# A change to a kernel

A Trainium2 kernel in Tile. Each change is traced through the code before it is run; then its result is given, and at the end why.

## The inputs

From the reference program:

~~~python
D_MODEL = 1024
BATCH = 1
SEQ = 256
DEPTH = 1
GLA_HEADS = 4
GLA_DK = 64
GLA_DV = 128
GLA_LOWRANK = 16
GLA_TAU = 16.0
GLA_CHUNK = 64
MOBA_HEADS = 8
MOBA_DH = 64
MOBA_BLOCK = 256
MOBA_TOPK = 3
MOBA_QCHUNK = 128
REL_BUCKETS = 32
REL_MAX_DIST = 128
MEM_LEN = 256
MEM_HEADS = 4
MEM_DH = 128
N_GROUPS = 4
EXPERTS_PER_GROUP = 8
N_EXPERTS = N_GROUPS * EXPERTS_PER_GROUP
TOPK_IN_GROUP = 2
D_EXPERT = 512
MOE_BLOCK = 128
EPS = 1e-6
GLA_QK = GLA_HEADS * GLA_DK
GLA_V = GLA_HEADS * GLA_DV
MOBA_W = MOBA_HEADS * MOBA_DH
MEM_W = MEM_HEADS * MEM_DH
IN_SPLITS = (GLA_QK, GLA_QK, GLA_V, GLA_V, GLA_LOWRANK, MOBA_W, MOBA_W, MOBA_W, D_MODEL, D_MODEL)
D_IN = sum(IN_SPLITS)
SPLIT_POINTS = tuple(sum(IN_SPLITS[:i + 1]) for i in range(len(IN_SPLITS) - 1))
DEPTH_2 = 2
DIFF_HEADS = 4
DIFF_HEAD_DIM = 64
DIFF_WIDTH = DIFF_HEADS * 2 * DIFF_HEAD_DIM
SB_HEADS = 8
SB_HEAD_DIM = 64
SB_WIDTH = SB_HEADS * SB_HEAD_DIM
IN_COLS = 3 * DIFF_WIDTH + 3 * SB_WIDTH + 2 * D_MODEL
def setup_inputs(seed=0):
    out = dict(first_inputs(seed))
    for name, value in second_inputs(seed + 1).items():
        if name != "x":
            out[name + "_2"] = value
    return out
def setup_inputs(seed=0):
    import zlib
    import numpy as np
    out = dict(_drawn_inputs(seed))
    spreads = {}
    factors = {'g_mem': 4.167,
     'g_cross': 3.888,
     'b_gate_2': 8.0,
     'diff_subln_2': 4.814,
     'norm_ffn_2': 3.074,
     'norm_final_2': 8.043,
     'g_moe': 3.242,
     'b_router_group': 8.0,
     'b_router_expert': 3.523}
    for name, (base, spread) in spreads.items():
        noise = np.random.default_rng([zlib.crc32(name.encode()), seed]).standard_normal(out[name].shape)
        drawn = base * np.exp(spread * noise) if base else spread * noise
        out[name] = __import__('jax').numpy.asarray(drawn.astype(out[name].dtype))
    for name, factor in factors.items():
        out[name] = (out[name] * factor).astype(out[name].dtype)
    return out
~~~

## The kernel

This version passes the check below. Parts that the changes do not touch are left out, as marked.

~~~python
import collections
import functools
import itertools
import math
from contextlib import ExitStack
import numpy as np
import concourse.bass as bass
import concourse.tile as tile
from concourse import mybir
from concourse._compat import with_exitstack
F32 = mybir.dt.float32
F32R = mybir.dt.float32r
# ... lines 13 to 16 left out
P = 128
T = 256
NT = T // P
D = 1024
KD = D // P
KC = 2
RAW = 4
MOE_RAW = 16
LAG = 3
PAST = 16
OVER = 9
GAINS = 8
SECOND = 7
SHARES = 8
WARM = 3
# ... lines 32 to 37 stand in the diff
BUCKET_FROM = [16, 19, 21, 24, 27, 31, 35, 40, 46, 52, 59, 67, 77, 87, 99, 113]
def _bucket(d):
    return d if d < 16 else 16 + sum(d >= b for b in BUCKET_FROM) - 1
def make_consts():
    i = np.arange(P)
    s, c = i[:, None], i[None, :]
    f = np.float32
    cols = {}
    cols["ident"] = (s == c).astype(f)
    cols["tri16"] = ((s <= c) & (s // 64 == c // 64)).astype(f) / f(16.0)
    cols["nlincl"] = -(s >= c).astype(f)
    cols["nones"] = -np.ones((P, P), f)
# ... lines 50 to 59 left out
    cols["order"] = np.broadcast_to(np.arange(32, dtype=f), (P, 32))
# ... lines 61 to 74 left out
    where, at = {}, 0
# ... lines 76 to 80 left out
GROUPS = (("ident", "ones", "before", "comb", "slots", "index", "down_from", "order"), ("tri16", "bucket"),
          ("cos", "sin", "cneg", "kltq", "nlincl", "nones"))
CONSTS, WHERE = make_consts()
@with_exitstack
def forward(ctx: ExitStack, tc: tile.TileContext, a: dict, out: bass.AP, dbg=None, upto=99):
    nc = tc.nc
    mm = nc.tensor.matmul
    const = ctx.enter_context(tc.tile_pool(name="const", bufs=1))
    big = ctx.enter_context(tc.tile_pool(name="big", bufs=1))
# ... lines 90 to 93 left out
    gbp = ctx.enter_context(tc.tile_pool(name="gbp", bufs=1))
    sml = ctx.enter_context(tc.tile_pool(name="sml", bufs=3))
    psm = ctx.enter_context(tc.tile_pool(name="psm", bufs=4, space=bass.MemoryType.PSUM))
    pst = ctx.enter_context(tc.tile_pool(name="pst", bufs=2, space=bass.MemoryType.PSUM))
    psa = ctx.enter_context(tc.tile_pool(name="psa", bufs=2, space=bass.MemoryType.PSUM))
    dram = ctx.enter_context(tc.tile_pool(name="dram", bufs=1, space=bass.MemoryType.DRAM))
    def new(pool, shape, dt=F32, name="t", **kw):
        return pool.tile(shape, dt, name=name, tag=name, **kw)
    def bcast_rows(ap, n=P):
        return bass.AP(tensor=ap.tensor, offset=ap.offset, ap=[[0, n]] + [list(x) for x in ap.ap])
    x = new(big, [P, NT, D], name="x")
# ... lines 105 to 115 left out
    ident = cst("ident")
    mhalf = new(const, [P, 8], name="mhalf")
    nc.vector.memset(mhalf, -0.5)
    def rstd_of(ss, n, dim, name):
        v = new(sml, [P, 8], name="v_" + name)
        nc.vector.tensor_scalar(v[:, :n], ss, 1.0 / dim, EPS, op0=ALU.mult, op1=ALU.add)
# ... lines 122 to 124 left out
    def gain(ap, pool=gbp, eng=nc.sync):
        g = new(pool, [P, D], name="gain")
        eng.dma_start(out=g, in_=bcast_rows(ap))
        return g
    def split(pool, shape, name):
        return new(pool, shape, F32R, name=name + "h"), new(pool, shape, F32R, name=name + "l")
    def free(ins):
        return ins
    def pe_only(ins):
        return keep(ins)
    def transpose_split(src, hi, lo, t, nk, scale=None, order=free):
# ... lines 136 to 142 stand in the diff
            order(nc.vector.tensor_sub(l, ps[:, :nk], h.bitcast(F32)))
        else:
            nc.scalar.activation(h, ps[:, :nk], AF.Copy, scale=scale)
            nc.vector.scalar_tensor_tensor(l, ps[:, :nk], scale, h.bitcast(F32), op0=ALU.mult, op1=ALU.subtract)
    def new_h(pool=big, pre="h"):
        return [split(pool, [P, 4, T], pre + n) for n in "AB"]
    def slices(*halves):
        return [(h[0][:, k], h[1][:, k]) for h in halves for k in range(h[0].shape[1])]
    class Norm:
        def __init__(self, g, pool=big, pre="h"):
            self.g, self.h = g, new_h(pool, pre)
            self.ss = new(sml, [P, 2, NT], name="ss" + pre)
        def feed(self, src, t, half, lag=0):
            hs = slice(half * 512, half * 512 + 512)
            xg = new(tmp, [P, 512], name="xg")
            nc.vector.tensor_mul(xg, src, self.g[:, hs])
            if lag:
                soon(lag, lambda: transpose_split(xg, *self.h[half], t, 4, order=pe_only))
            else:
                transpose_split(xg, *self.h[half], t, 4)
            sq = new(tmp, [P, 512], name="sq", bufs=1)
            nc.scalar.activation(sq, src, AF.Square, accum_out=self.ss[:, half, t:t + 1])
        def feed_later(self, *v):
            self.feed(*v, lag=FEED)
        def done(self):
            s2 = new(sml, [P, NT], name="s2")
            nc.vector.tensor_add(s2, self.ss[:, 0], self.ss[:, 1])
            self.r = rstd_of(s2, NT, D, "n")
            self.xs = slices(*self.h)
            return self
        def scale(self, t):
            return self.r[:, t:t + 1]
    def norm_rows(src, g, out):
        ss = new(sml, [P, 1], name="ss")
        nc.scalar.activation(out, src, AF.Square, accum_out=ss)
        r = rstd_of(ss, 1, D, "n")
        nc.vector.scalar_tensor_tensor(out, src, r[:, 0:1], g, op0=ALU.mult, op1=ALU.mult)
    def scaled(dst, src, r, eng):
        if eng == "s":
            nc.scalar.activation(dst, src, AF.Copy, scale=r)
        else:
            nc.vector.tensor_scalar(dst, src, r, None, op0=ALU.mult)
    def keep(ins):
        return tc.keep_in_program_order(ins)
# ... lines 187 to 189 left out
    def load(parts, kc, n, pool=wraw, tag="raw"):
        raw = chunk(pool, tag, kc, n)
        at = 0
        for src in parts:
            w = src.shape[1]
            nc.sync.dma_start(out=raw[:, :kc, at:at + w], in_=src.rearrange("(k p) n -> p k n", p=P))
            at += w
        return raw
    def high(raw, kc, n, order=free):
        h = chunk(whi, "wh", kc, n, F32R)
        order(nc.scalar.activation(h[:, :kc], raw[:, :kc], AF.Copy))
        return h
    def low(raw, h, kc, n, order=free, eng=nc.vector):
        l = chunk(wlo, "wl", kc, n, F32R)
        order(eng.tensor_sub(l[:, :kc], raw[:, :kc], h[:, :kc].bitcast(F32)))
        return l
    def halves(raw, kc, n, *order):
        h = high(raw, kc, n, *order)
# ... lines 208 to 221 stand in the diff
        step = KC if n == 512 else nk
        chunks = [(k0, min(step, nk - k0)) for k0 in range(0, nk, step)]
        def go(t, k0, kc, wh, wl):
            for i, (part, ww) in enumerate(((0, wh), (1, wh), (0, wl))):
                for k in range(kc):
                    order(mm(ps[t][:, :n], xs[k0 + k][part][:, t * P:(t + 1) * P], ww[:, k, :n],
                             start=(k0 == 0 and i == 0 and k == 0), stop=(k0 + kc == nk and i == 2 and k == kc - 1)))
                    passed()
        held = []
        for c, (k0, kc) in enumerate(chunks):
            ww = wload([p[k0 * P:(k0 + kc) * P, :] for p in parts], kc, n)
            if c < len(chunks) - tail:
                for t in range(NT):
                    go(t, k0, kc, *ww)
            else:
                held.append((k0, kc, *ww))
        if loaded:
            loaded()
        for t in range(NT):
            for c in held:
                go(t, *c)
            evac(t, ps[t])
    def add_to_x(xs, W, then=None, loaded=None, order=free):
        for half in range(2):
            hs = slice(half * 512, (half + 1) * 512)
            def evac(t, ps):
                nc.vector.tensor_add(x[:, t, hs], x[:, t, hs], ps)
                if then:
                    then(x[:, t, hs], t, half)
            dense(xs, [W[:, hs]], 512, evac, 3 if half else 1, loaded if half else None, order)
    def dump(name, ap):
        if dbg is not None and name in dbg:
            nc.sync.dma_start(out=dbg[name], in_=ap)
    gmix = gain(a["g_mix"][0], eng=nc.gpsimd)
    nc.scalar.preload_act_table_set("natural_log_exp_and_others")
    n1 = Norm(gmix)
    for t in range(NT):
        for half in range(2):
            n1.feed(x[:, t, half * 512:half * 512 + 512], t, half)
    n1.done()
    w_in = a["w_in"][0]
    mix = ExitStack()
    mp = mix.enter_context(tc.tile_pool(name="mixp", bufs=1))
# ... lines 265 to 270 left out
    pt = new(psa, [P, 512], name="at")
    for i, (part, ww) in enumerate(((0, wah), (1, wah), (0, wa_l))):
        for k in range(KD):
            mm(pt[:, 0:T], ww[:, k], n1.xs[k][part], start=(i == 0 and k == 0), stop=(i == 2 and k == KD - 1))
    alT = new(mp, [16, T], name="alT")
    nc.vector.tensor_copy(alT, pt[0:16, 0:T])
    pl = new(psa, [P, NT, 256], name="at")
    la = new(mp, [P, NT, 256], name="la")
    for t in range(NT):
        mm(pl[:, t], alT[:, t * P:(t + 1) * P], wal, start=True, stop=True)
        nc.vector.scalar_tensor_tensor(la[:, t], pl[:, t], n1.scale(t), bal, op0=ALU.mult, op1=ALU.add)
    az = new(mp, [P, 512], name="th", bufs=2).rearrange("p (t n) -> p t n", t=NT)
    nc.scalar.activation(az, la, AF.Abs)
    nc.scalar.activation(az, az, AF.Exp, scale=-1.0)
    nc.scalar.activation(az, az, AF.Ln, bias=1.0)
    nc.vector.scalar_tensor_tensor(la, la, 0.0, az, op0=ALU.min, op1=ALU.subtract)
    pbt = new(psa, [P, 2, T], name="at")
# ... lines 288 to 291 left out
    nc.scalar.activation(bT, pbt.rearrange("p j (n c) -> p (j n) c", c=64), AF.Copy)
# ... lines 293 to 297 left out
    nc.scalar.activation(eqp, d1, AF.Exp)
    nc.scalar.activation(d1, d1, AF.Exp, scale=-1.0)
    nc.scalar.activation(d2, d2, AF.Exp, scale=-1.0)
    nc.scalar.activation(bT, bT, AF.Exp)
# ... lines 302 to 304 left out
    def evac(t, pp):
        qk = new(tmp, [P, 512], name="rows")
        scaled(qk, pp, n1.scale(t), "s")
        ps = new(pst, [P, 4, P], name="tp")
        for k in range(4):
            nc.tensor.transpose(ps[:, k, :], qk[:, k * P:(k + 1) * P], ident)
        ts = slice(t * P, (t + 1) * P)
        nc.vector.scalar_tensor_tensor(qe[:, :, ts], ps[:, 0:2], 0.125, qe[:, :, ts], op0=ALU.mult, op1=ALU.mult)
        nc.vector.tensor_mul(ke[:, :, ts], ke[:, :, ts], ps[:, 2:4])
        nc.vector.scalar_tensor_tensor(qi[:, :, ts], ps[:, 0:2], 0.125, qi[:, :, ts], op0=ALU.mult, op1=ALU.mult)
        nc.vector.tensor_mul(kd[:, :, ts], kd[:, :, ts], ps[:, 2:4])
    dense(n1.xs, [w_in[:, 0:512]], 512, evac)
# ... lines 317 to 321 left out
    pb = new(psa, [P, 512], name="at")
    mm(pb[0:8, 0:384], rbaug, cst("bucket")[0:33], start=True, stop=True)
    brow = new(tmp, [P, 512], name="rows")[0:8, 0:384]
# ... lines 325 to 329 left out
    bias = new(mp, [P, 8, 384], name="bias")
    for off, cols in ((127, slice(0, 256)), (255, slice(256, 384))):
        skew = bass.AP(tensor=rdram.tensor, offset=rdram.offset + off,
                       ap=[[8 * 384 - 1, P], [384, 8], [1, cols.stop - cols.start]])
        nc.gpsimd.dma_start(out=bias[:, :, cols], in_=skew)
# ... lines 335 to 337 left out
    pk = new(pst, [P, NT, 2, P], name="tp")
    for t in range(NT):
        for j in range(2):
            nc.tensor.transpose(pk[:, t, j], kd[:, j, t * P:(t + 1) * P], ident)
    nc.scalar.activation(kds, pk, AF.Copy)
    attm = new(mp, [P, 2, 2, NT, P], name="attm")
    nc.gpsimd.memset(attm, 0.0)
    for hh in range(2):
        ps = new(psa, [P, 2, NT, P], name="at")
        for j in range(2):
            for t in range(NT):
                ts = slice(t * P, (t + 1) * P)
# ... lines 350 to 354 left out
    def rows_into(dst, nrm):
        return lambda t, ps: scaled(dst[:, t], ps, nrm.scale(t), "sv"[t])
    dense(n1.xs, [w_in[:, 512:1024]], 512, rows_into(vg, n1))
    st = new(mp, [P, 3, 2, 2, P], name="st")
    nc.gpsimd.memset(st, 0.0)
    for n in range(3):
        t, c2 = n // 2, n % 2
        rows = slice(c2 * 64, (c2 + 1) * 64)
        ps = new(psa, [P, 2, 256], name="at")
        for j in range(2):
            mm(ps[:, j], kds[rows, t, j], vg[rows, t, j * 256:(j + 1) * 256], start=True, stop=True)
        for j in range(2):
            for hh in range(2):
                hr = slice(hh * 64, (hh + 1) * 64)
                src = ps[hr, j, hh * P:(hh + 1) * P]
                if n == 0:
                    nc.vector.tensor_copy(st[hr, 0, j, hh], src)
# ... lines 372 to 388 stand in the diff
    og = new(mp, [P, NT, 512], name="og")
    for t in range(NT):
        po = new(psa, [P, 4, P], name="at")
        for h in range(4):
            j, hh = h // 2, h % 2
            mm(po[:, h], attm[:, hh, j, t], vg[:, t, h * P:(h + 1) * P], start=True, stop=False, skip_group_check=True)
            for c2 in range(2):
# ... lines 396 to 398 left out
                mm(po[c2 * 64:(c2 + 1) * 64, h], qi[:, j, n * 64:(n + 1) * 64], st[:, n - 1, j, hh],
                   start=False, stop=True, skip_group_check=True)
        sq = new(tmp, [P, 512], name="sq", bufs=1)
        nc.scalar.activation(sq, po, AF.Square)
        ss = new(sml, [P, 4], name="ss4")
        nc.vector.tensor_reduce(ss, sq.rearrange("p (h d) -> p h d", h=4), axis=AX.X, op=ALU.add)
        r = rstd_of(ss, 4, 128, "g")
# ... lines 406 to 419 stand in the diff
    sums = new(mp, [P, NT, 8], name="sums")
    nmx = new(mp, [P, NT, 8], name="nmx")
    for h in range(8):
        rows = slice((h % 2) * 64, (h % 2) * 64 + 64)
        ps = new(psa, [P, 512], name="at")
        softmax_scores(h, ps, qTm, kTm, rows, h // 2)
        z = bias[:, h]
        nc.vector.tensor_add(z, z, ps[:, 0:384])
# ... lines 428 to 437 stand in the diff
    po = [new(psm, [P, 512], name="mm") for _ in range(NT)]
    for h in range(8):
        pT = transpose_probs(bias[:, h], mp)
        vs = slice(h * 64, (h + 1) * 64)
        mm(po[0][:, vs], pT[:, 2], vm[:, 0, vs], start=True, stop=True, skip_group_check=True)
        mm(po[1][:, vs], pT[:, 0], vm[:, 0, vs], start=True, stop=False, skip_group_check=True)
        mm(po[1][:, vs], pT[:, 1], vm[:, 1, vs], start=False, stop=True, skip_group_check=True)
    rs = new(mp, [P, NT, 8], name="rs")
    nc.vector.reciprocal(rs, sums)
    omT = new(mp, [P, 4, T], F32R, name="qTm"), new(mp, [P, 4, T], F32R, name="kTm")
    for t in range(NT):
        om = new(tmp, [P, 512], name="rows")
# ... lines 450 to 464 stand in the diff
                if bias is None:
# ... lines 466 to 481 stand in the diff
            m = split(pool, [P, 4, T], names[half])
            halves.append(m)
            def evac(t, ps, hs=hs, m=m):
                nc.vector.scalar_tensor_tensor(zg[:, 1, t, hs], zg[:, 1, t, hs], 1.0, ps, op0=ALU.add, op1=ALU.mult)
                nc.vector.tensor_add(zg[:, 0, t, hs], zg[:, 0, t, hs], zg[:, 1, t, hs])
                soon(FEED, lambda: transpose_split(zg[:, 0, t, hs], *m, t, 4, scale=0.5, order=pe_only))
            dense(slices(o2), [W2[:, hs]], 512, evac, tail=2 if half else 1, order=keep)
        add_to_x(slices(*halves), Wout, then, order=keep)
    gates(n1, zg, w_in, 3088)
    ogT = split(mp, [P, 4, T], "mA")
    for t in range(NT):
        th = new(mp, [P, 512], name="th", bufs=2)
        nc.scalar.activation(th, rg[:, t], AF.Tanh, scale=0.5)
        nc.vector.scalar_tensor_tensor(th, th, 1.0, rg[:, t], op0=ALU.add, op1=ALU.mult)
        nc.vector.tensor_mul(th, th, gglab)
        nc.vector.tensor_mul(og[:, t], og[:, t], th)
        transpose_split(og[:, t], *ogT, t, 4, scale=0.5)
    gate_tanh(zg)
    n2 = Norm(gain(a["g_cross"][0]))
    merge(mp, zg, ogT, omT, ("mA", "mB"), a["w_proj_gla"][0], a["w_proj_moba"][0], a["w_out"][0], n2.feed_later)
    n2.done()
    mix.close()
    rawstack = ExitStack()
    rowp = rawstack.enter_context(tc.tile_pool(name="rowp", bufs=1, reuse_waits="tile"))
    moeraw = rawstack.enter_context(tc.tile_pool(name="moeraw", bufs=MOE_RAW, reuse_waits="tile"))
    def finish():
        for t in range(NT):
            nc.sync.dma_start(out=out[0, t * P:(t + 1) * P, :], in_=x[:, t])
# ... lines 510 to 517 stand in the diff
    wg, wu, wd = a["w_exp_gate"][0], a["w_exp_up"][0], a["w_exp_down"][0]
    ahead, ready = collections.deque(), collections.deque()
    def halved(i, h, eng=nc.vector):
        ready.append((h, low(first[i], h, KC, 512, keep, eng)))
    with tc.tile_pool(name="crossp", bufs=1, reuse_waits="tile") as cp:
        qTc = new(cp, [P, 4, T], name="qTc")
        dense(n2.xs, [a["w_cq"][0]], 512, rows_T(qTc, n2, 128.0 ** -0.5), tail=2)
        oT = split(cp, [P, 4, T], "ocT")
        pm = []
        for h in range(4):
            ps = new(psm, [P, NT, T], name="mm")
            for t in range(NT):
                mm(ps[:, t], qTc[:, h, t * P:(t + 1) * P], kTc[:, h], start=True, stop=True)
# ... lines 531 to 534 left out
            for t in range(NT):
                nc.scalar.activation(p[:, t], ps[:, t], AF.Exp, bias=nm[:, t:t + 1], accum_out=sm[:, t:t + 1])
            rc = new(sml, [P, NT], name="rc")
            nc.vector.reciprocal(rc, sm)
            for t in range(NT):
                nc.vector.tensor_scalar(p[:, t], p[:, t], rc[:, t:t + 1], None, op0=ALU.mult)
            pm.append(p)
        for h in range(4):
            p = pm[h]
            pt = new(pst, [P, NT, T], name="tp")
            for b in range(2):
                for t in range(NT):
                    nc.tensor.transpose(pt[:, b, t * P:(t + 1) * P], p[:, t, b * P:(b + 1) * P], ident)
            pT = new(cp, [P, NT, T], name="pTc", bufs=2)
            nc.any.tensor_copy(pT, pt)
            po = new(psa, [P, 512], name="at")
            for b in range(2):
                mm(po[:, 0:T], vc[:, b, h * P:(h + 1) * P], pT[:, b], start=(b == 0), stop=(b == 1))
            nc.scalar.activation(oT[0][:, h], po[:, 0:T], AF.Copy)
            nc.vector.tensor_sub(oT[1][:, h], po[:, 0:T], oT[0][:, h].bitcast(F32))
        gmoe = gain(a["g_moe"][0])
        xgm = new(cp, [P, NT, D], name="xgm")
        ssm = new(sml, [P, 2, NT], name="ssm")
        hTf = [new(big, [P, 4, T], F32R, name=n).bitcast(F32) for n in ("hAh", "hBh")]
# ... lines 559 to 562 left out
        def feed_moe(src, t, half):
            hs = slice(half * 512, half * 512 + 512)
            if half and t == 0:
                pl.extend(new(psm, [P, 512], name="mm") for _ in range(NT))
                for i in range(NT):
                    logits(i, 0)
            nc.vector.tensor_mul(xgm[:, t, hs], src, gmoe[:, hs])
            if half and t == 0:
                halved(0, high(first[0], KC, 512, keep))
            ps = new(pst, [P, 4, P], name="tp")
            for k in range(4):
                keep(nc.tensor.transpose(ps[:, k, :], xgm[:, t, half * 512 + k * P:half * 512 + (k + 1) * P], ident))
            sq = new(tmp, [P, 512], name="sq", bufs=1)
            nc.scalar.activation(sq, src, AF.Square, accum_out=ssm[:, half, t:t + 1])
# ... lines 577 to 579 left out
        xr = new(rowp, [P, NT, D], name="xr")
# ... lines 581 to 587 left out
        add_to_x(slices(oT), a["w_co"][0], feed_moe, lambda: first.extend(
# ... lines 589 to 601 left out
    mp = moe.enter_context(tc.tile_pool(name="moep", bufs=1, reuse_waits="tile"))
    mp2 = moe.enter_context(tc.tile_pool(name="moep2", bufs=1, reuse_waits="tile"))
    def s3(name, n):
        return new(mp, [P, NT, n], name=name)
# ... lines 606 to 608 left out
    before, ones = counting[:, 0], counting[:, 1]
    nc.gpsimd.tensor_copy(before, cst("before"))
# ... lines 611 to 616 left out
    order, down_from = cst("order"), cst("down_from")
    def first_max(v, n, name, op=ALU.is_equal):
        m, at, mi, oh = s3("m" + name, 1), s3("at%d" % n, n), s3("mi" + name, 1), s3("oh" + name, n)
# ... lines 620 to 622 left out
        nc.vector.tensor_reduce(mi, at, axis=AX.X, op=ALU.max)
        keep(tt(oh, at, b3(mi, n), op=op))
        return m, oh
    pk = new(psm, [P, 512], name="mm")
    for _ in range(WARM):
# ... lines 628 to 638 left out
    keep(tt(am, oh1, oh2, op=ALU.add))
# ... lines 640 to 662 left out
        for fn, args in agenda.pop(clock[0], ()):
# ... lines 664 to 672 left out
        ps = new(pst, [P, 4, 2, 2, 32], name="tp")
# ... lines 674 to 678 left out
    def put(k0, ps, units=(0, 1)):
        views = [(xs2[i][:, k0:k0 + 4, 0::2], ps[:, :, i]) for i in units]
        for v, src in views:
            keep(nc.scalar.copy(v[:, :, :, 0], src))
        for v, src in views:
# ... lines 684 to 692 left out
        keep(tt(e2, m2, m1, op=ALU.subtract))
# ... lines 694 to 696 left out
        keep(nc.vector.tensor_reduce(gs, ge, axis=AX.X, op=ALU.add))
        keep(nc.vector.tensor_scalar(den, e2, 1.0, None, op0=ALU.add))
# ... lines 699 to 702 left out
        keep(tt(den, den, pg, op=ALU.mult))
        yield
        keep(tt(e2, e2, den, op=ALU.mult))
        keep(tt(wt, oh1, b3(den, 32), op=ALU.mult))
        yield
        keep(tt(oh2, oh2, b3(e2, 32), op=ALU.mult))
        yield
        keep(tt(wt, wt, oh2, op=ALU.add))
# ... lines 711 to 751 left out
        for src, go in chunks:
# ... lines 753 to 766 left out
        ps = new(psm, [P, 512], name="mm")
# ... lines 768 to 778 left out
    def up(u):
# ... lines 780 to 783 left out
        ps = new(psm, [P, 2, 4, 64], name="mm")
# ... lines 785 to 788 left out
        def hidden():
# ... lines 790 to 792 left out
            hs = hs2[u % 2]
# ... lines 794 to 810 left out
        for half in range(2):
            at(LAG - 2 + 2 * half, lambda *v: keep(nc.scalar.copy(*v)), Yg[u][:, half], Y[half])
    def scatter(units, first, step, lag):
        def piece(t, half):
            hs = slice(half * 512, (half + 1) * 512)
# ... lines 816 to 821 left out
        for half in range(2):
# ... lines 823 to 825 left out
        ps = new(pst, [P, 512], name="tp")
# ... lines 827 to 830 left out
    def hs(half):
        return slice(half * 512, half * 512 + 512)
    def add(t, half, u):
        lhs, rhs = (ident, x[:, t, hs(half)]) if u is None else (sT[u][:, t * P:(t + 1) * P], Yg[u][:, half])
        keep(mm(sums[half][t], lhs, rhs, start=(u is None), stop=(u == last)))
    def overflow():
# ... lines 837 to 839 left out
        with tc.For_i(0, n, 1) as i:
            idt = new(mp, [1, 1], I32, name="idt")
            nc.sync.dma_start(out=idt, in_=iddram[bass.ds(i, 1)].rearrange("(o n) -> o n", o=1))
            for t in range(NT):
                for half in range(2):
                    hs = slice(half * 512, half * 512 + 512)
# ... lines 846 to 924 left out
    xg, tp = {}, {}
    def feed(v):
        t, half = v
        xg[v] = new(tmp, [P, 512], name="xg")
        keep(nc.vector.tensor_mul(xg[v], sums[half][t], g12[:, hs(half)]))
    def turn(v):
        tp[v] = new(pst, [P, 4, P], name="tp")
        for k in range(4):
            keep(nc.tensor.transpose(tp[v][:, k, :], xg[v][:, k * P:(k + 1) * P], ident))
    def place(v, part):
        t, half = v
# ... lines 936 to 938 left out
        else:
            keep(nc.vector.tensor_sub(l, tp[v], h.bitcast(F32)))
    def store(v):
        t, half = v
        keep(nc.scalar.copy(x[:, t, hs(half)], sums[half][t]))
    a0, a1, b0, b1 = both
    for v in (a0, a1):
        add(*v, last)
        store(v)
        feed(v)
    turn(a0)
    add(*b0, last)
# ... lines 951 to 953 left out
    add(*b1, last)
    store(b0)
    feed(b0)
# ... lines 957 to 960 left out
    feed(b1)
# ... lines 962 to 966 left out
    for t, half in both:
        sq = new(tmp, [P, 512], name="sq", bufs=1)
        nc.scalar.activation(sq, x[:, t, hs(half)], AF.Square, accum_out=n3.ss[:, half, t:t + 1])
    n3.done()
    for t, half in both:
        v = x[:, t, hs(half)]
        nc.vector.tensor_mul(v, v, gf[:, hs(half)])
# ... lines 974 to 979 left out
    r2 = rstd_of(s2, NT, D, "f")
    for t in range(NT):
        nc.vector.tensor_scalar(x[:, t], x[:, t], n3.scale(t), None, op0=ALU.mult)
# ... lines 983 to 992 left out
    cneg, kltq, nlincl, nones = cst("cneg"), cst("kltq"), cst("nlincl"), cst("nones")
    def heads8(v):
        return v.rearrange("p (h d) -> p h d", h=8)
    def layer(l, nrm, nxt):
        lam_init = 0.8 - 0.6 * math.exp(-0.3 * l)
        W = a["w_in_2"][l]
        tc.keep_in_program_order(nc.scalar.preload_act_table_set("natural_log_exp_and_others"))
        with tc.tile_pool(name="attp%d" % l, bufs=1, reuse_waits="tile") as ap:
# ... lines 1001 to 1005 left out
            nc.vector.tensor_reduce(nlam, lq, axis=AX.X, op=ALU.add)
            nc.scalar.activation(nlam, nlam, AF.Exp)
            nc.vector.tensor_sub(nlam[:, 0:1], nlam[:, 1:2], nlam[:, 0:1])
            nc.vector.tensor_scalar(nlam[:, 0:1], nlam[:, 0:1], -lam_init, None, op0=ALU.add)
            sub = new(ap, [P, P], name="sub")
            nc.gpsimd.dma_start(out=sub, in_=bcast_rows(a["diff_subln_2"][l]))
# ... lines 1012 to 1025 stand in the diff
                        nc.vector.scalar_tensor_tensor(o, v, r, c.to_broadcast(list(o.shape)), op0=ALU.mult, op1=ALU.mult)
                    times(a8, src, ct[:, t:t + 1])
# ... lines 1028 to 1047 stand in the diff
                for c in range(2):
                    for t, ks in ((0, slice(256, 384)), (1, slice(0, 256))):
                        nc.scalar.activation(z[:, c, ks], z[:, c, ks], AF.Exp, bias=nm[:, c, t:t + 1], accum_out=sm[:, c, t:t + 1])
                nc.vector.reciprocal(sm, sm)
                nc.vector.tensor_scalar(sm[:, 1], sm[:, 1], nlam[:, 0:1], None, op0=ALU.mult)
# ... lines 1053 to 1067 stand in the diff
                nc.vector.tensor_reduce(ss, sq.rearrange("p (h d) -> p h d", h=4), axis=AX.X, op=ALU.add)
                r = rstd_of(ss, 4, 128, "d")
# ... lines 1070 to 1113 stand in the diff
            merge(ap, zg, odT, osT, ("odT", "osT"), a["w_o_diff_2"][l], a["w_o_sb_2"][l], a["w_out_2"][l], n5.feed_later)
            n5.done()
        Wf = a["w_ffn_in_2"][l]
        F = Wf.shape[1] // 2
        NF = F // P
        with tc.tile_pool(name="ffnp%d" % l, bufs=1, reuse_waits="tile") as fp:
            gT = split(fp, [P, NF, T], "gT")
            for b in range(F // 256):
                def evac(t, ps, b=b):
                    sg = new(tmp, [P, 512], name="rows")[:, 0:256]
                    r = n5.scale(t)
                    nc.scalar.activation(sg, ps[:, 0:256], AF.Sigmoid, scale=r)
                    nc.vector.scalar_tensor_tensor(sg, ps[:, 0:256], r, sg, op0=ALU.mult, op1=ALU.mult)
                    nc.vector.scalar_tensor_tensor(sg, ps[:, 256:512], r, sg, op0=ALU.mult, op1=ALU.mult)
                    soon(SOON, lambda: transpose_split(sg, gT[0][:, 2 * b:2 * b + 2], gT[1][:, 2 * b:2 * b + 2], t, 2, order=pe_only))
                dense(n5.xs, [Wf[:, b * 256:(b + 1) * 256], Wf[:, F + b * 256:F + (b + 1) * 256]], 512, evac,
                      tail=2 if b == 0 else 1, order=keep)
            n6 = nxt() if nxt else None
            add_to_x(slices(gT), a["w_ffn_out_2"][l], n6.feed_later if n6 else None, order=keep)
        return n6.done() if n6 else None
    n4 = layer(0, n3, lambda: Norm(gain(a["norm_attn_2"][1])))
    if upto <= 4:
        return finish()
    class Last:
        def __init__(self):
            self.g = gain(a["norm_final_2"])
            self.ss = new(sml, [P, 2, NT], name="ssl")
        def feed_later(self, src, t, half):
            sq = new(tmp, [P, 512], name="sq", bufs=1)
            ss = self.ss[:, half, t:t + 1]
            nc.scalar.activation(sq, src, AF.Square, accum_out=ss)
            if half == 0:
                nc.vector.tensor_scalar(ss, ss, 1.0 / D, EPS, op0=ALU.mult, op1=ALU.add)
                nc.vector.tensor_mul(src, src, self.g[:, 0:512])
                return
            v, r = new(sml, [P, 1], name="vl"), new(sml, [P, 1], name="rl")
            nc.vector.scalar_tensor_tensor(v, ss, 1.0 / D, self.ss[:, 0, t:t + 1], op0=ALU.mult, op1=ALU.add)
            nc.gpsimd.tensor_tensor(r, v, mhalf[:, 0:1], op=ALU.pow)
            nc.scalar.activation(x[:, t, 0:512], x[:, t, 0:512], AF.Copy, scale=r)
            nc.vector.scalar_tensor_tensor(src, src, r, self.g[:, 512:1024], op0=ALU.mult, op1=ALU.mult)
            for i, eng in enumerate((nc.scalar, nc.sync)):
                eng.dma_start(out=out[0, t * P:(t + 1) * P, i * 512:(i + 1) * 512], in_=x[:, t, i * 512:(i + 1) * 512])
# ... lines 1156 to 1161 stand in the diff
        'w_in_2', 'b_gate_2', 'diff_lambda_2', 'diff_subln_2', 'w_o_diff_2', 'w_o_sb_2', 'w_out_2', 'norm_ffn_2',
        'w_ffn_in_2', 'w_ffn_out_2', 'norm_final_2']
def kernel(**inputs):
    import concourse.bacc as bacc
    from concourse.bass_utils import run_bass_kernel_spmd
    nc = bacc.Bacc("TRN2", target_bir_lowering=False, num_devices=1)
    arrays, args = {}, {}
    for name in _INS + ["consts"]:
        v = CONSTS if name == "consts" else np.ascontiguousarray(inputs[name])
        arrays[f"in_{name}_dram"] = v
        args[name] = nc.dram_tensor(f"in_{name}_dram", v.shape, mybir.dt.from_np(v.dtype), kind="ExternalInput").ap()
    out = nc.dram_tensor("out_dram", (1, T, D), F32, kind="ExternalOutput").ap()
    with tile.TileContext(nc) as tc:
        forward(tc, args, out)
    r = run_bass_kernel_spmd(nc, [arrays], core_ids=[0])
    return r.results[0]["out_dram"]
~~~

## The check

Each version is built for the chip and then run in the instruction-level simulator with its race detector on. The run must end, and the outputs must be finite and agree with the reference within bounds. A version can fail by a data race, a semaphore race, a deadlock, NaN or inf, wrong values, a read of memory that it has not written, or a refusal by the build. The simulator fills memory that was never written with NaN and refuses most reads of bytes that still belong to an earlier tile. Tile gives a tile its slot at its first write; tiles of one tag take their slots in the order in which the code first writes them, while other ready work may be reordered; a deadlock over slots is found when the kernel is built. The race detector takes semaphore waits and drains, with what follows from them, as order. Queue order serves between TensorE's matmuls and transposes, except in the row-tile case below; on another engine it does not order a compute instruction's write after an earlier compute instruction's read, whatever the distance. It also counts as data races, when nothing orders them, two engines on one PSUM bank and 32-partition quadrant, reads included; two matmuls from different row tiles of one tiling mode into one bank and quadrant; and two Pool instructions in which different Q7 cores both read or both write the same 16 partitions, the cores being counted from each operand's start partition. A wait on an engine's compute instruction covers its earlier compute instructions. Most reads of SBUF or PSUM bytes last written under another tensor's name are refused, padding included.

## Change 1, to the kernel above

~~~diff
--- before.py
+++ after.py
@@ -32,6 +32,13 @@
 ADDS = 3
 FEED = 16
 SOON = 16
+TURN = 16
+DIFF = 24
+SOFTMAX = 36
+PROBS = 12
+STICK_FROM = 72
+STICK = 32
+LOGS = 24
 ADDX = (2, 5, 3, 7)
 EPS = 1e-6
 NEG = -1e30
@@ -136,7 +143,7 @@
         ps = new(pst, [P, 4, P], name="tp")
         for k in range(nk):
             order(nc.tensor.transpose(ps[:, k, :], src[:, k * P:(k + 1) * P], ident))
-        order = (lambda ins: ins) if order is pe_only else order
+        order = free if order is pe_only else order
         h, l = hi[:, :, t * P:(t + 1) * P], lo[:, :, t * P:(t + 1) * P]
         if scale is None:
             order(nc.scalar.activation(h, ps[:, :nk], AF.Copy))
@@ -208,14 +215,15 @@
         return h, low(raw, h, kc, n, *order)
     def wload(parts, kc, n):
         return halves(load(parts, kc, n), kc, n)
-    waiting = collections.deque()
-    def soon(n, fn):
-        waiting.append([n, fn])
+    waiting, products = [], [0]
+    def soon(n, fn, *args):
+        waiting.append((products[0] + n, fn, args))
     def passed():
-        for v in waiting:
-            v[0] -= 1
-        while waiting and waiting[0][0] <= 0:
-            waiting.popleft()[1]()
+        products[0] += 1
+        due = [v for v in waiting if v[0] <= products[0]]
+        waiting[:] = [v for v in waiting if v[0] > products[0]]
+        for _, fn, args in due:
+            fn(*args)
     def dense(xs, parts, n, evac, tail=1, loaded=None, order=free):
         nk = len(xs)
         ps = [new(psm, [P, 512], name="mm") for _ in range(NT)]
@@ -372,17 +380,30 @@
                 else:
                     nc.vector.scalar_tensor_tensor(st[hr, n, j, hh], st[hr, n - 1, j, hh], dec[hr, j * 4 + n:j * 4 + n + 1],
                                                    src, op0=ALU.mult, op1=ALU.add)
+    mem = new(mp, [P, 2, NT, D], name="zg")[:, 0]
+    for t in range(NT):
+        nc.sync.dma_start(out=mem[:, t], in_=a["mem"][0, t * P:(t + 1) * P, :])
+    nmem = Norm(gain(a["g_mem"]), mp, "m")
+    for half in range(2):
+        for t in range(NT):
+            nmem.feed(mem[:, t, half * 512:half * 512 + 512], t, half)
+    nmem.done()
     vm = new(mp, [P, NT, 512], name="vm")
     qTm = new(mp, [P, 4, T], name="qTm")
     kTm = new(mp, [P, 4, T], name="kTm")
-    def rows_T(dst, nrm, scale=1.0):
+    def to_T(src, dst, t, scale, order):
+        ps = new(pst, [P, 4, P], name="tp")
+        for k in range(4):
+            order(nc.tensor.transpose(ps[:, k, :], src[:, k * P:(k + 1) * P], ident))
+        nc.scalar.activation(dst[:, :, t * P:(t + 1) * P], ps, AF.Copy, scale=scale)
+    def rows_T(dst, nrm, scale=1.0, lag=0):
         def evac(t, pp):
             qm = new(tmp, [P, 512], name="rows")
             scaled(qm, pp, nrm.scale(t), "vs"[t])
-            ps = new(pst, [P, 4, P], name="tp")
-            for k in range(4):
-                nc.tensor.transpose(ps[:, k, :], qm[:, k * P:(k + 1) * P], ident)
-            nc.scalar.activation(dst[:, :, t * P:(t + 1) * P], ps, AF.Copy, scale=scale)
+            if lag:
+                soon(lag, to_T, qm, dst, t, scale, keep)
+            else:
+                to_T(qm, dst, t, scale, free)
         return evac
     for i, dst in ((0, qTm), (1, kTm)):
         dense(n1.xs, [w_in[:, 1552 + 512 * i:2064 + 512 * i]], 512, rows_T(dst, n1, 0.125 if i == 0 else 1.0))
@@ -406,14 +427,6 @@
         nc.vector.tensor_mul(og[:, t].rearrange("p (h d) -> p h d", h=4), po,
                              r[:, 0:4].rearrange("p (h o) -> p h o", o=1).to_broadcast([P, 4, P]))
     dense(n1.xs, [w_in[:, 2576:3088]], 512, rows_into(vm, n1))
-    mem = new(mp, [P, 2, NT, D], name="zg")[:, 0]
-    for t in range(NT):
-        nc.sync.dma_start(out=mem[:, t], in_=a["mem"][0, t * P:(t + 1) * P, :])
-    nmem = Norm(gain(a["g_mem"]), mp, "m")
-    for half in range(2):
-        for t in range(NT):
-            nmem.feed(mem[:, t, half * 512:half * 512 + 512], t, half)
-    nmem.done()
     def softmax_scores(h, ps, qT, kT, rows, j):
         mm(ps[:, 0:256], qT[rows, j, P:2 * P], kT[rows, j, 0:256], start=True, stop=True)
         mm(ps[:, 256:384], qT[rows, j, 0:P], kT[rows, j, 0:P], start=True, stop=True)
@@ -428,10 +441,15 @@
         for t, ks in ((0, slice(256, 384)), (1, slice(0, 256))):
             nc.vector.tensor_reduce(nmx[:, t, h:h + 1], z[:, ks], axis=AX.X, op=ALU.max, negate=True)
             nc.scalar.activation(z[:, ks], z[:, ks], AF.Exp, bias=nmx[:, t, h:h + 1], accum_out=sums[:, t, h:h + 1])
-    def transpose_probs(p, pool):
+    kTc = new(big, [P, 4, T], name="kTc")
+    vc = new(big, [P, NT, 512], name="vc")
+    w_ckv = a["w_ckv"][0]
+    dense(nmem.xs, [w_ckv[:, 0:512]], 512, rows_T(kTc, nmem))
+    dense(nmem.xs, [w_ckv[:, 512:1024]], 512, rows_into(vc, nmem))
+    def transpose_probs(p, pool, order=free):
         ps = new(pst, [P, 512], name="tp")
         for b in range(3):
-            nc.tensor.transpose(ps[:, b * P:(b + 1) * P], p[:, b * P:(b + 1) * P], ident)
+            order(nc.tensor.transpose(ps[:, b * P:(b + 1) * P], p[:, b * P:(b + 1) * P], ident))
         pT = new(pool, [P, 3, P], name="pT", bufs=2)
         nc.any.tensor_copy(pT, ps[:, 0:384].rearrange("p (b q) -> p b q", b=3))
         return pT
@@ -450,15 +468,10 @@
         nc.vector.tensor_mul(om.rearrange("p (h d) -> p h d", h=8), po[t].rearrange("p (h d) -> p h d", h=8),
                              rs[:, t].rearrange("p (h o) -> p h o", o=1).to_broadcast([P, 8, 64]))
         transpose_split(om, *omT, t, 4)
-    kTc = new(big, [P, 4, T], name="kTc")
-    vc = new(big, [P, NT, 512], name="vc")
-    w_ckv = a["w_ckv"][0]
-    dense(nmem.xs, [w_ckv[:, 0:512]], 512, rows_T(kTc, nmem))
-    dense(nmem.xs, [w_ckv[:, 512:1024]], 512, rows_into(vc, nmem))
     rg = new(mp, [P, NT, 512], name="rg")
     dense(n1.xs, [w_in[:, 1024:1536]], 512, rows_into(rg, n1))
     zg = new(mp, [P, 2, NT, D], name="zg")
-    def gates(nrm, zg, W, base, bias=None):
+    def gates(nrm, zg, W, base, bias=None, order=free):
         for i in range(4):
             def evac(t, ps):
                 dst = zg[:, i // 2, t, (i % 2) * 512:(i % 2) * 512 + 512]
@@ -466,16 +479,16 @@
                     scaled(dst, ps, nrm.scale(t), "s")
                 else:
                     nc.vector.scalar_tensor_tensor(dst, ps, nrm.scale(t), bias[:, i * 512:(i + 1) * 512], op0=ALU.mult, op1=ALU.add)
-            dense(nrm.xs, [W[:, base + 512 * i:base + 512 * (i + 1)]], 512, evac)
+            dense(nrm.xs, [W[:, base + 512 * i:base + 512 * (i + 1)]], 512, evac, order=order)
     def gate_tanh(zg):
         for i in range(2):
             nc.scalar.activation(zg[:, i], zg[:, i], AF.Tanh, scale=0.5)
     def merge(pool, zg, o1, o2, names, W1, W2, Wout, then):
         for half in range(2):
             hs = slice(half * 512, (half + 1) * 512)
-            def evac(t, ps):
+            def evac(t, ps, hs=hs):
                 nc.vector.scalar_tensor_tensor(zg[:, 0, t, hs], zg[:, 0, t, hs], 1.0, ps, op0=ALU.add, op1=ALU.mult)
-            dense(slices(o1), [W1[:, hs]], 512, evac)
+            dense(slices(o1), [W1[:, hs]], 512, evac, order=keep)
         halves = []
         for half in range(2):
             hs = slice(half * 512, (half + 1) * 512)
@@ -510,8 +523,8 @@
     if upto <= 1:
         return finish()
     shared = [(big, "hAl"), (big, "hAh"), (big, "hBh")] + [(wraw, "raw")] * RAW
-    free = [(moeraw, "raw")] * MOE_RAW + [(big, n) for n in ("kTc", "vc", "hBl")] + [(gbp, "gain")]
-    raws = itertools.cycle(free[:-1] + shared[:1] + shared[3:] + free[-1:] + shared[1:3])
+    places = [(moeraw, "raw")] * MOE_RAW + [(big, n) for n in ("kTc", "vc", "hBl")] + [(gbp, "gain")]
+    raws = itertools.cycle(places[:-1] + shared[:1] + shared[3:] + places[-1:] + shared[1:3])
     closing = []
     def nextraw():
         return next(v for v in raws if not closing or v[0] is not big or v[1] in ("kTc", "vc"))
@@ -1012,14 +1025,9 @@
             nc.vector.tensor_scalar(sub, sub, 1.0 - lam_init, None, op0=ALU.mult)
             bg = new(ap, [P, 2 * D], name="bg")
             nc.gpsimd.dma_start(out=bg, in_=bcast_rows(a["b_gate_2"][l]))
-            def to_T(src, dst, t, scale=1.0):
-                ps = new(pst, [P, 4, P], name="tp")
-                for k in range(4):
-                    nc.tensor.transpose(ps[:, k, :], src[:, k * P:(k + 1) * P], ident)
-                nc.scalar.activation(dst[:, :, t * P:(t + 1) * P], ps, AF.Copy, scale=scale)
             qkT = [new(ap, [P, 4, T], name=n) for n in ("dqT", "dkT")]
             for i in range(2):
-                def evac(t, ps):
+                def evac(t, ps, i=i):
                     ra, rb_ = new(tmp, [P, 512], name="rows"), new(ap, [P, 512], name="th", bufs=2)
                     src, a8, b8, r = heads8(ps), heads8(ra), heads8(rb_), nrm.scale(t)
                     def times(o, v, c):
@@ -1028,20 +1036,20 @@
                     times(b8[:, :, 0:32], src[:, :, 32:64], snt[:, t:t + 1, 0:32])
                     times(b8[:, :, 32:64], src[:, :, 0:32], snt[:, t:t + 1, 32:64])
                     nc.vector.tensor_add(ra, ra, rb_)
-                    to_T(ra, qkT[i], t, scale=0.125 if i == 0 else 1.0)
-                dense(nrm.xs, [W[:, 512 * i:512 * (i + 1)]], 512, evac, tail=2 if i == 0 else 1)
+                    soon(TURN, to_T, ra, qkT[i], t, 0.125 if i == 0 else 1.0, keep)
+                dense(nrm.xs, [W[:, 512 * i:512 * (i + 1)]], 512, evac, tail=2 if i == 0 else 1, order=keep)
             dv = new(ap, [P, NT, 512], name="dv")
-            dense(nrm.xs, [W[:, 1024:1536]], 512, rows_into(dv, nrm))
             qT, kT = qkT
             od = new(ap, [P, NT, 512], name="od")
-            for h in range(4):
+            odT = split(ap, [P, 4, T], "odT")
+            def diff_scores(h):
                 z = new(ap, [P, 2, 384], name="z", bufs=2)
                 nm, sm = new(sml, [P, 2, NT], name="dnm"), new(sml, [P, 2, NT], name="dsm")
                 for c in range(2):
                     rows = slice(c * 64, (c + 1) * 64)
                     ps = new(psa, [P, 512], name="at")
-                    mm(ps[:, 0:256], qT[rows, h, P:2 * P], kT[rows, h, 0:256], start=True, stop=True)
-                    mm(ps[:, 256:384], qT[rows, h, 0:P], kT[rows, h, 0:P], start=True, stop=True)
+                    keep(mm(ps[:, 0:256], qT[rows, h, P:2 * P], kT[rows, h, 0:256], start=True, stop=True))
+                    keep(mm(ps[:, 256:384], qT[rows, h, 0:P], kT[rows, h, 0:P], start=True, stop=True))
                     nc.vector.tensor_add(z[:, c], ps[:, 0:384], cneg)
                 nc.vector.tensor_reduce(nm[:, :, 1], z[:, :, 0:256], axis=AX.X, op=ALU.max, negate=True)
                 nc.vector.tensor_reduce(nm[:, :, 0], z[:, :, 256:384], axis=AX.X, op=ALU.max, negate=True)
@@ -1053,15 +1061,20 @@
                 for t, ks in ((0, slice(256, 384)), (1, slice(0, 256))):
                     nc.vector.tensor_scalar(z[:, 1, ks], z[:, 1, ks], sm[:, 1, t:t + 1], None, op0=ALU.mult)
                     nc.vector.scalar_tensor_tensor(z[:, 0, ks], z[:, 0, ks], sm[:, 0, t:t + 1], z[:, 1, ks], op0=ALU.mult, op1=ALU.add)
-                wT = transpose_probs(z[:, 0], ap)
+                soon(SOFTMAX, diff_turn, h, z)
+            def diff_turn(h, z):
+                soon(PROBS, diff_out, h, transpose_probs(z[:, 0], ap, keep))
+            def diff_out(h, wT):
                 hs = slice(h * P, (h + 1) * P)
                 po = new(psa, [P, NT, P], name="at")
-                mm(po[:, 0], wT[:, 2], dv[:, 0, hs], start=True, stop=True)
-                mm(po[:, 1], wT[:, 0], dv[:, 0, hs], start=True, stop=False)
-                mm(po[:, 1], wT[:, 1], dv[:, 1, hs], start=False, stop=True)
+                keep(mm(po[:, 0], wT[:, 2], dv[:, 0, hs], start=True, stop=True))
+                keep(mm(po[:, 1], wT[:, 0], dv[:, 0, hs], start=True, stop=False))
+                keep(mm(po[:, 1], wT[:, 1], dv[:, 1, hs], start=False, stop=True))
                 nc.any.tensor_copy(od[:, :, hs], po)
-            odT = split(ap, [P, 4, T], "odT")
-            for t in range(NT):
+                if h == 3:
+                    for t in range(NT):
+                        soon(1 + 8 * t, diff_norm, t)
+            def diff_norm(t):
                 sq = new(tmp, [P, 512], name="sq", bufs=1)
                 nc.scalar.activation(sq, od[:, t], AF.Square)
                 ss = new(sml, [P, 4], name="ss4")
@@ -1070,44 +1083,55 @@
                 for h in range(4):
                     hs = slice(h * P, (h + 1) * P)
                     nc.vector.scalar_tensor_tensor(od[:, t, hs], od[:, t, hs], r[:, h:h + 1], sub, op0=ALU.mult, op1=ALU.mult)
-                transpose_split(od[:, t], *odT, t, 4)
-            skT = [new(ap, [P, 4, T], name=n) for n in ("dqT", "dkT")]
+                soon(SOFTMAX, lambda: transpose_split(od[:, t], *odT, t, 4, order=pe_only))
+            for h in range(4):
+                soon(TURN + 8 + DIFF * h, diff_scores, h)
+            dense(nrm.xs, [W[:, 1024:1536]], 512, rows_into(dv, nrm), order=keep)
+            skT = [new(ap, [P, 4, T], name=n) for n in ("sqT", "skT")]
             for i in range(2):
-                dense(nrm.xs, [W[:, 1536 + 512 * i:2048 + 512 * i]], 512, rows_T(skT[i], nrm, 0.125 if i == 0 else 1.0))
+                dense(nrm.xs, [W[:, 1536 + 512 * i:2048 + 512 * i]], 512, rows_T(skT[i], nrm, 0.125 if i == 0 else 1.0, TURN), order=keep)
             sv = new(ap, [P, NT, 512], name="sv")
-            dense(nrm.xs, [W[:, 2560:3072]], 512, rows_into(sv, nrm))
             sqT, skT = skT
             osT = split(ap, [P, 4, T], "osT")
             def diag(v):
                 return v.rearrange("p (b q) -> p b q", b=3)[:, 0::2]
             kq2 = kltq[:, None, :].to_broadcast([P, 2, P])
-            for j in range(4):
-                po = new(pst, [P, 512], name="tp")
-                for c in range(2):
-                    rows = slice(c * 64, (c + 1) * 64)
-                    ps = new(psa, [P, 512], name="at")
-                    mm(ps[:, 0:256], skT[rows, j, 0:P], sqT[rows, j, :], start=True, stop=False, skip_group_check=True)
-                    mm(ps[:, 256:384], skT[rows, j, P:2 * P], sqT[rows, j, P:2 * P], start=False, stop=False, skip_group_check=True)
-                    lr = new(ap, [P, 384], name="lr", bufs=2)
-                    nc.scalar.activation(lr, ps[:, 0:384], AF.Abs)
-                    nc.scalar.activation(lr, lr, AF.Exp, scale=-1.0)
-                    nc.scalar.activation(lr, lr, AF.Ln, bias=1.0)
-                    nc.vector.scalar_tensor_tensor(lr, ps[:, 0:384], 0.0, lr, op0=ALU.max, op1=ALU.add)
-                    nc.vector.tensor_mul(diag(lr), diag(lr), kq2)
-                    mm(ps[:, 0:256], nlincl, lr[:, 0:256], start=False, stop=False, skip_group_check=True)
-                    mm(ps[:, 128:256], nones, lr[:, 256:384], start=False, stop=False, skip_group_check=True)
-                    mm(ps[:, 256:384], nlincl, lr[:, 256:384], start=False, stop=True, skip_group_check=True)
-                    aw = new(ap, [P, 384], name="aw", bufs=2)
-                    nc.scalar.activation(aw, ps[:, 0:384], AF.Exp)
-                    nc.vector.scalar_tensor_tensor(diag(aw), diag(aw), 3e38, kq2, op0=ALU.min, op1=ALU.mult)
-                    h = 2 * j + c
-                    vs = slice(h * 64, (h + 1) * 64)
-                    mm(po[rows, 0:256], sv[:, 0, vs], aw[:, 0:256], start=True, stop=False, skip_group_check=True)
-                    mm(po[rows, 128:256], sv[:, 1, vs], aw[:, 256:384], start=False, stop=True, skip_group_check=True)
-                nc.scalar.activation(osT[0][:, j], po[:, 0:256], AF.Copy)
-                nc.vector.tensor_sub(osT[1][:, j], po[:, 0:256], osT[0][:, j].bitcast(F32))
+            po = {}
+            def stick_scores(j, c):
+                rows = slice(c * 64, (c + 1) * 64)
+                ps = new(psa, [P, 512], name="at")
+                keep(mm(ps[:, 0:256], skT[rows, j, 0:P], sqT[rows, j, :], start=True, stop=False, skip_group_check=True))
+                keep(mm(ps[:, 256:384], skT[rows, j, P:2 * P], sqT[rows, j, P:2 * P], start=False, stop=False, skip_group_check=True))
+                lr = new(ap, [P, 384], name="lr", bufs=2)
+                nc.scalar.activation(lr, ps[:, 0:384], AF.Abs)
+                nc.scalar.activation(lr, lr, AF.Exp, scale=-1.0)
+                nc.scalar.activation(lr, lr, AF.Ln, bias=1.0)
+                nc.vector.scalar_tensor_tensor(lr, ps[:, 0:384], 0.0, lr, op0=ALU.max, op1=ALU.add)
+                nc.vector.tensor_mul(diag(lr), diag(lr), kq2)
+                soon(LOGS, stick_sums, j, c, ps, lr)
+            def stick_sums(j, c, ps, lr):
+                keep(mm(ps[:, 0:256], nlincl, lr[:, 0:256], start=False, stop=False, skip_group_check=True))
+                keep(mm(ps[:, 128:256], nones, lr[:, 256:384], start=False, stop=False, skip_group_check=True))
+                keep(mm(ps[:, 256:384], nlincl, lr[:, 256:384], start=False, stop=True, skip_group_check=True))
+                aw = new(ap, [P, 384], name="aw", bufs=2)
+                nc.scalar.activation(aw, ps[:, 0:384], AF.Exp)
+                nc.vector.scalar_tensor_tensor(diag(aw), diag(aw), 3e38, kq2, op0=ALU.min, op1=ALU.mult)
+                soon(PROBS, stick_out, j, c, aw)
+            def stick_out(j, c, aw):
+                if c == 0:
+                    po[j] = new(pst, [P, 512], name="tp")
+                rows, v = slice(c * 64, (c + 1) * 64), po[j]
+                vs = slice((2 * j + c) * 64, (2 * j + c + 1) * 64)
+                keep(mm(v[rows, 0:256], sv[:, 0, vs], aw[:, 0:256], start=True, stop=False, skip_group_check=True))
+                keep(mm(v[rows, 128:256], sv[:, 1, vs], aw[:, 256:384], start=False, stop=True, skip_group_check=True))
+                if c:
+                    nc.scalar.activation(osT[0][:, j], v[:, 0:256], AF.Copy)
+                    nc.vector.tensor_sub(osT[1][:, j], v[:, 0:256], osT[0][:, j].bitcast(F32))
+            for i, v in enumerate(itertools.product(range(4), range(2))):
+                soon(STICK_FROM + STICK * i, stick_scores, *v)
+            dense(nrm.xs, [W[:, 2560:3072]], 512, rows_into(sv, nrm), order=keep)
             zg = new(ap, [P, 2, NT, D], name="zg")
-            gates(nrm, zg, W, 3072, bias=bg)
+            gates(nrm, zg, W, 3072, bias=bg, order=keep)
             keep(nc.scalar.preload_act_table_set("sigmoid_and_others"))
             gate_tanh(zg)
             n5 = Norm(gain(a["norm_ffn_2"][l]))
@@ -1156,6 +1180,7 @@
         def done(self):
             return None
     layer(1, n4, Last)
+    assert not waiting
 _INS = ['x', 'mem', 'g_mem', 'rel_bias', 'g_mix', 'w_in', 'w_alpha_up', 'b_alpha', 'g_gla_head', 'w_proj_gla',
         'w_proj_moba', 'w_out', 'g_cross', 'w_cq', 'w_ckv', 'w_co', 'g_moe', 'w_router_group', 'b_router_group',
         'w_router_expert', 'b_router_expert', 'w_exp_gate', 'w_exp_up', 'w_exp_down', 'g_final', 'norm_attn_2',
~~~

### Trace

**Step 1. Hunks, in the diff's order.**
- Constants: TURN 16, DIFF 24, SOFTMAX 36, PROBS 12, STICK_FROM 72, STICK 32, LOGS 24.
- `transpose_split`: a lambda becomes `free`.
- `soon`/`passed`: a FIFO of countdowns becomes a list of absolute due counts on `products[0]`.
- `mem`/`nmem` move ahead of `vm` (tag "zg" in `mp`, tags mAh to mBl, "gain").
- `to_T` becomes general, and `rows_T` gains `lag`.
- The `kTc`/`vc` denses move before `transpose_probs`, which gains `order`.
- `gates` and `merge` take `order`/keep.
- The list `free` becomes `places`.
- Layer: q/k turns, differential heads, norms and stick heads become `soon` callbacks. New tags "sqT" and "skT", 4 KiB each per partition.
- `assert not waiting` at the end.

**Step 2. The new queue.** `due = [v for v in waiting if v[0] <= products[0]]` is formed first, `waiting[:]` is then cut in place, and the callbacks run afterwards. A callback that calls `soon` appends to the cut list, so nothing is lost. All delays are at least 1. Callbacks issue transposes and matmuls directly and never call `passed`, so there is no re-entry. The machinery holds.

**Step 3. Names.** The function `free` is now a default in `rows_T` and `transpose_probs`. Was it overwritten by the list `free = [(moeraw...`? That line is now `places = ...`, with both uses renamed. `evac(t, ps, i=i)` and `hs=hs` bind per trip. The lambda in `diff_norm` captures its own parameter `t`. These close.

**Step 4. Early mem.** `mem` takes the single "zg" slot. The gate `zg` comes after `nmem.feed` has read `mem` in program order. The mA tags are taken again by `ogT` only after both `nmem.xs` denses. "gain" passes from `gmix`, whose reads ended in `n1.feed`, to `g_mem`. `kTc` and `vc` are written before the cross section reads them. No fault here.

**Step 5. Units of the counter.** `passed()` stands inside `for k in range(kc)`, so `go` counts 3·kc. With n = 512 the step is KC = 2: 6 per `go`, 12 per chunk over NT = 2. An eight-slice dense counts 48; a four-slice dense, as in `merge`, counts 24.

**Step 6. Layer clock, from 0 at its first dense.**
- q: 1–48, tail 2, evacuations at 36 and 48; turns at 52 and 64.
- k: 49–96, evacuations at 90 and 96; turns at 106 and 112.
- `soon(TURN + 8 + DIFF * h, diff_scores, h)` is called at 96: due 120, 144, 168, 192. The first, at 120, follows the last k turn at 112.
- dv: 97–144, complete at 144.
- `diff_turn`: 156, 180, 204, 228. `diff_out`: 168, 192, 216, 240. The first reads `dv` after 144.
- `diff_norm`: 241 and 249. Its transposes: 277 and 285.

So `odT` is full at 285. Every reader on this branch follows its writer in the code.

**Step 7. Stick inputs.** sq dense: 145–192, turns at 202 and 208. sk dense: 193–240, turns at 250 and 256. At 240 the loop calls `soon(STICK_FROM + STICK * i, stick_scores, *v)` for i = 0..7: due at 312, 344, 376, 408, 440, 472, 504, 536. sv dense: 241–288, complete at 288. The first trip: scores at 312, sums at 336, output at 348. Both operands and `sv` exist. A middle trip, i = 3: 408, 432, 444; it closes `po[1]` and writes `osT[...][:, 1]`. The last, i = 7, is (j, c) = (3, 1): scores 536, sums 560, output 572.

**Step 8. Does 572 precede the reader of `osT`?** `gates` runs four eight-slice denses, 289–480. `merge` then runs W1 on `slices(o1)`, i.e. `odT`, twice at 24 each: 481–504 and 505–528. W2 on `slices(o2)` starts at 529. For half 0, tail is 1: chunk 0 (k = 0, 1) spans 529–540; chunk 1 (k = 2, 3) is held, with t = 0 at 541–546 and t = 1 at 547–552.

These products take `xs[k0 + k][part]` from `osT[0][:, 2..3]` and `osT[1][:, 2..3]`. Column 2 was written by i = 5 at 440 + 60 - 24 + 32 = 508, checked directly: scores 472, plus 24, plus 12, is 508. Column 3 is written only under `if c:` in `stick_out(3, 1)`, at 572. `stick_out(3, 0)` at 540 writes PSUM `po[3]` only.

So the matmuls at 541–552 are issued in the code ahead of the only writer of column 3. Does anything wait for it? `merge` has no flush of `waiting`; `assert not waiting` stands only after layer 1 and looks at the queue, not at order. Dependencies are taken from the order in which accesses are traced, so the later write is made to follow this read, not the reverse.

**Step 9. What the read finds.** The tile `osT` got its slot at its first write (column 0, at 380), so the access itself is placed. Column 3 of both halves holds whatever lay there: bytes of an earlier pool's tensor, or never-written NaN. Either is a refused or unwritten read, already in layer 0. `keep` on both sets of matmuls holds them to this order, so no reordering rescues it.

**Step 10. Remaining places.** `lr` and `aw`: at most one head's `lr` is open between scores and sums (24 against a spacing of 32), with two buffers. PSUM "at": one stick tile is open at a time, of two. Tag "tp": `po[3]` is held 540–572, while the merge transposes due at 562 and 568 need slots. The other of the two slots serves both in turn, since slots come from a free pool. If that were rotation instead, a cycle could arise; the allocator is described as a free pool, so this is only a minor risk.

"rows": the two tiles of q are turned at 52 and 64, before k's evacuations at 90 and 96. The new `osT` for half 1 is first written at 564 + 16 = 580, after the last W2 read at 576; no slot cycle. The `tmp` buffer count is left out. The added 8 KiB of `sqT`/`skT` cannot be totalled from the printed lines.

**Step 11. Weighing.** One fault is certain on every schedule: W2 of half 0 reads `osT[:, 3]` at products 541–552, while its only write comes at 572. Space and slot cycles stay possible but unsupported. Forecast: the build succeeds and the simulator refuses the read of bytes not yet written for this tile. Should the bytes pass as data, NaN or wrong values would follow.

Verdict before the run: it reads memory that it has not written, or goes out of bounds (chance of passing: 5 in 100).

### Result

The version read memory that it had not written, or went out of bounds.

~~~text
RuntimeError: Attempt to read data for sbuf tensor osTh_8089 (id: 1828) accessed memory that's potentially conflicting with
  - raw_7287 (line 108, id: 1671)
~~~

## Trying a fix

Steps 8 and 9 found it: `osTh_8089` is the high half of `osT`, whose column 3 is read at 541–552 and written at 572. Its bytes still belong to `raw_7287`. The last `stick_out` must come by 540; the head schedule sets that time, so it is repaired there.

~~~diff
--- before.py
+++ after.py
@@ -37,6 +37,6 @@
 SOFTMAX = 36
 PROBS = 12
-STICK_FROM = 72
-STICK = 32
+STICK_FROM = 48
+STICK = 24
 LOGS = 24
 ADDX = (2, 5, 3, 7)
~~~

Scores now fall at 288 to 456, sums at 312 to 480, outputs at 324 to 492. The first output follows `sv` at 288, and the last precedes the read at 541. Scores of one head now share a count with the previous head's sums, so two `lr` and two "at" tiles are live, exactly their buffers; each third follows the first's last use. A fault further on, hidden so far, is the main remaining risk. Chance of passing: 86 in 100.

The patched version passed the check.

The run confirms that column 3 is written in time and the new spacing brings no fault the check sees; no chip ran it. The patch cures the fault, giving up part of the deferral: the last output comes at 492, barely into `merge`'s products. "must come by 540" is too strict: product 541 reads slice 2 and 542 first reads slice 3, so 541 would do. By the count, `STICK = 27` alone gives 537 (not run).

## Why change 1 failed

The rule is the check's: most reads of bytes last written under another tensor's name are refused, this matmul's among them. Dependencies follow program order, so the only writer of column 3, coming later in the code, cannot serve the read. Before the change the stick heads were written out in full ahead of `gates` and `merge`, and that order protected the read.

The result on a chip would be wrong too: by the code the matmuls precede the only writer, so they would multiply stale data (not run).

The trace in hindsight. Step 8 decided it, and the recount agrees. Step 9 foresaw an earlier tensor's bytes, which the message bears out.

Step 3 has one slip of wording: `free` is a default in `transpose_probs`, but in `rows_T` it is only the argument passed to `to_T` when `lag` is 0.

Step 10 rested on the unprinted `tmp` buffer count, on a space sum it could not form, and on the free-pool allocator for tag "tp". The run reached the simulator, so the build found no slot cycle and enough space for `sqT` and `skT`; the patched version keeps both tiles. There `po[3]` is held from 468 to 492, clear of the transposes at 562 and 568, so the overlap named there is gone.

To carry over. When work is deferred by a count of products, add up the whole chain of delays for each item, the last included, and compare it with the count at which the first consumer of that item's output is issued. An assertion that the queue is empty at the end does not check that order.
